# A change to a kernel

A Trainium2 kernel in Tile. Each change is traced through the code before it is run; then its result is given, and at the end why.

## The inputs

From the reference program:

~~~python
D_MODEL = 2048
BATCH = 1
SEQ = 256
DEPTH = 1
DEC_BATCH = 8
DEC_SEQ = 8
PAST_LEN = 2048
PAGE_SIZE = 128
MIX_WIDTH = D_MODEL
RET_HEADS = 4
RET_DK = 256
RET_DV = 256
RET_WIDTH = RET_HEADS * RET_DV
RET_CHUNK = 128
ROPE_BASE = 10000.0
POOL_WINDOWS = (2, 4, 8, 16)
POOL_GROUPS = len(POOL_WINDOWS)
POOL_WIDTH = MIX_WIDTH - RET_WIDTH
POOL_GC = POOL_WIDTH // POOL_GROUPS
POOL_BUF = max(POOL_WINDOWS) - 1
D_FF = int(math.ceil(8 * D_MODEL / 3 / 256) * 256)
IN_WIDTH = 2 * RET_HEADS * RET_DK + 2 * RET_WIDTH + POOL_WIDTH
EPS = 1e-6
kernel_name = "hybrid_retention_pool_decoder_step"
_drawn_inputs = setup_inputs
def setup_inputs(seed: int = 0) -> dict:
    key = jax.random.key(seed)
    ks = jax.random.split(key, 20)
    f32 = jnp.float32
    def nrm(k, shape, scale):
        return jax.random.normal(k, shape, f32) * scale
    return {
        "x_prompt": nrm(ks[0], (BATCH, SEQ, D_MODEL), 1.0),
        "x_sample": nrm(ks[1], (DEC_BATCH, DEC_SEQ, D_MODEL), 1.0),
        "state_ret": nrm(ks[2], (DEC_BATCH, RET_HEADS, RET_DK, RET_DV), 0.1),
        "state_pool": nrm(ks[3], (DEC_BATCH, POOL_BUF, POOL_WIDTH), 1.0),
        "norm_mix_pre": 1.0 + nrm(ks[4], (D_MODEL,), 0.02),
        "norm_mix_post": 1.0 + nrm(ks[5], (D_MODEL,), 0.02),
        "w_in": nrm(ks[6], (D_MODEL, IN_WIDTH), D_MODEL ** -0.5),
        "ret_norm_w": 1.0 + nrm(ks[7], (RET_WIDTH,), 0.02),
        "w_pool": nrm(ks[8], (POOL_GROUPS, POOL_GC, POOL_GC), POOL_GC ** -0.5),
        "pool_scale": 1.0 + nrm(ks[9], (POOL_WIDTH,), 0.02),
        "w_out": nrm(ks[10], (MIX_WIDTH, D_MODEL), MIX_WIDTH ** -0.5),
        "norm_ffn_pre": 1.0 + nrm(ks[11], (D_MODEL,), 0.02),
        "norm_ffn_post": 1.0 + nrm(ks[12], (D_MODEL,), 0.02),
        "w_gate": nrm(ks[13], (D_MODEL, D_FF), D_MODEL ** -0.5),
        "w_up": nrm(ks[14], (D_MODEL, D_FF), D_MODEL ** -0.5),
        "w_down": nrm(ks[15], (D_FF, D_MODEL), D_FF ** -0.5),
    }
def setup_inputs(seed=0):
    import zlib
    import numpy as np
    out = dict(_drawn_inputs(seed))
    spreads = {}
    factors = {'norm_mix_post': 3.322,
     'ret_norm_w': 6.109,
     'pool_scale': 4.177,
     'norm_ffn_pre': 3.485,
     'norm_ffn_post': 5.024}
    for name, (base, spread) in spreads.items():
        noise = np.random.default_rng([zlib.crc32(name.encode()), seed]).standard_normal(out[name].shape)
        drawn = base * np.exp(spread * noise) if base else spread * noise
        out[name] = __import__('jax').numpy.asarray(drawn.astype(out[name].dtype))
    for name, factor in factors.items():
        out[name] = (out[name] * factor).astype(out[name].dtype)
    return out
~~~

## The kernel

This version passes the check below.

~~~python
from contextlib import ExitStack
import numpy as np
import concourse.bass as bass
import concourse.tile as tile
from concourse import mybir
from concourse.masks import make_identity
from concourse._compat import with_exitstack
F32 = mybir.dt.float32
F32R = mybir.dt.float32r
AF = mybir.ActivationFunctionType
ALU = mybir.AluOpType
PSUM = bass.MemoryType.PSUM
P = 128
D = 2048
KT = D // P
T = 320
TP = 256
TS = 64
NB = 8
NS = 8
H = 4
DK = 256
FF = 5632
EPS = 1e-6
WINDOWS = (2, 4, 8, 16)
PB = 15
SEG = PB + NS
EXT = PB + TP + NB * SEG
N_IN = 10
N_GU = 22
WIDE = 2
PHASES = (6, 5, 6, 5)
AHEAD = (2, 3)
WARM = 11
N_POOL = 2
N_ADDED = 5
RAW = 4
FINE = 2
VEC = {}
_at = 0
for _n, _w in (("mix_pre", 16), ("mix_post", 16), ("ffn_pre", 16), ("ffn_post", 16), ("ret_w", 8), ("pool_s", 8)):
    VEC[_n] = (_at, _w)
    _at += _w
N_VEC = _at
CON = {}
_at = 0
for _n, _w in (("mask_s", 4 * TS), ("kdec", 8), ("kdec_s", 4), ("qdec", 4), ("sel", TS), ("rcnt", 4 * PB)):
    CON[_n] = (_at, _w)
    _at += _w
N_CON = _at
def _constants():
    f32 = np.float32
    inv_freq = f32(1) / (10000.0 ** (np.arange(0, DK, 2, dtype=np.float64) / DK)).astype(f32)
    pos = np.concatenate([np.arange(TP), np.repeat(2048 + np.arange(NS), NB)]).astype(f32)
    ang = (inv_freq[:, None] * pos[None, :]).astype(f32).astype(np.float64)
    trig = np.concatenate([np.cos(ang), np.sin(ang)], axis=1).astype(f32)
    con = np.zeros((P, N_CON), np.float64)
    mask = np.zeros((H, P, P + TP), np.float64)
    lg = np.log(1.0 - 2.0 ** (-5.0 - np.arange(H)))
    ks = DK ** -0.5
    j = np.arange(P)[:, None]
    i = np.arange(TP)[None, :]
    for h in range(H):
        mask[h, :, P:] = np.where(i >= j, np.exp((i - j) * lg[h]), 0.0) * ks
        a = CON["mask_s"][0] + TS * h
        sj = np.arange(TS)[:, None]
        si = np.arange(TS)[None, :]
        ok = (sj % NB == si % NB) & (si >= sj)
        con[:TS, a : a + TS] = np.where(ok, np.exp((si - sj) // NB * lg[h]), 0.0) * ks
        for t in range(2):
            con[:, CON["kdec"][0] + 2 * h + t] = np.exp((TP - 1 - (np.arange(P) + P * t)) * lg[h]) * ks
        con[:TS, CON["kdec_s"][0] + h] = np.exp((NS - 1 - np.arange(TS) // NB) * lg[h]) * ks
        con[:16, CON["qdec"][0] + h] = np.exp((np.arange(16) % NS + 1) * lg[h])
    r = np.arange(P)
    con[r, CON["sel"][0] + r % NS * NB + r // 16] = 1.0
    for g, w in enumerate(WINDOWS):
        a = CON["rcnt"][0] + PB * g
        con[:, a : a + PB] = 1.0 / np.minimum(np.arange(PB) + 1, w)[None, :]
    decay = [float(np.exp(NS * x)) for x in lg]
    return trig, con.astype(f32), mask.astype(f32), decay
@with_exitstack
def layer_kernel(ctx, tc, x, vec, trig, con, mask, pool_in, s_ret, w_in, w_pool, w_out, w_gu, w_dn,
                 y, o_rp, o_pp, o_rs, o_ps, decay):
    nc = tc.nc
    const = ctx.enter_context(tc.tile_pool(name="const", bufs=1))
    slots = ctx.enter_context(tc.tile_pool(name="slots", bufs=1))
    wp = ctx.enter_context(tc.tile_pool(name="wp", bufs=4))
    keep = ctx.enter_context(tc.tile_pool(name="keep", bufs=1))
    dram = ctx.enter_context(tc.tile_pool(name="dram", bufs=4, space=bass.MemoryType.DRAM))
    psm = ctx.enter_context(tc.tile_pool(name="psm", bufs=5, space=PSUM))
    psa = ctx.enter_context(tc.tile_pool(name="psa", bufs=3, space=PSUM))
    vec_t = const.tile([P, N_VEC], F32, name="vec_t")
    nc.gpsimd.dma_start(out=vec_t, in_=vec)
    con_t = const.tile([P, N_CON], F32, name="con_t")
    ones = const.tile([P, P], F32, name="ones")
    nc.vector.memset(ones, 1.0)
    eps_t = const.tile([P, 1], F32, name="eps_t")
    nc.vector.memset(eps_t, EPS)
    ident = const.tile([P, P], F32, name="ident")
    make_identity(nc, ident)
    first = const.tile([P, 1], F32, name="first")
    def col(name, i, p=P):
        a = VEC[name][0] + i
        return vec_t[:p, a : a + 1]
    def cst(name, lo, n, p=P):
        a = CON[name][0] + lo
        return con_t[:p, a : a + n]
    def aux(name):
        return psa.tile([P, 512], F32, tag="aux", name=name)
    def keep_warm(n, name):
        ps = aux(f"warm_{name}")
        for i in range(n):
            nc.tensor.matmul(ps[:, :P], ones, ones, start=True, stop=True)
    def block(dtype, tag, name, width, **kw):
        flat = wp.tile([P, 2 * 512], dtype, tag=tag, name=f"{tag[1:] if tag[0] == 'w' else tag}_{name}", **kw)
        return flat[:, : 2 * width].rearrange("p (k x) -> p k x", k=2)
    def halves(src, name, step=2, between=None):
        hi = block(F32R, "whi", name, src.shape[2])
        lo = block(F32R, "wlo", name, src.shape[2])
        for k in range(0, 2, step):
            ks = slice(k, k + step)
            nc.scalar.copy(hi[:, ks], src[:, ks])
            if between:
                between()
            nc.vector.tensor_tensor(lo[:, ks], src[:, ks], hi[:, ks].bitcast(F32), op=ALU.subtract)
        return hi, lo
    def mm3(ps, w, x_, start, stop):
        (wh, wl), (xh, xl) = w, x_
        nc.tensor.matmul(ps, wh, xh, start=start, stop=False)
        nc.tensor.matmul(ps, wh, xl, start=False, stop=False)
        nc.tensor.matmul(ps, wl, xh, start=False, stop=stop)
    def mm2(ps, w, xh, start):
        nc.tensor.matmul(ps, w[0], xh, start=start, stop=False)
        nc.tensor.matmul(ps, w[1], xh, start=False, stop=False)
    queue, raws, parts = [], {}, {}
    at = dict(load=0, split=0, use=0, ahead=AHEAD[0])
    def next_weights(between=None):
        at["use"] += 1
        prepare(between)
        return parts.pop(at["use"] - 1)
    def prepare(between=None):
        while at["split"] < min(at["use"] + at["ahead"], len(queue)):
            while at["load"] < min(at["split"] + RAW, len(queue)):
                n = at["load"]
                src, name, before, _ = queue[n]
                raws[n] = block(F32, "raw", name, src.shape[2], bufs=RAW)
                step = 1 if n < FINE else 2
                for k in range(0, 2, step):
                    if before:
                        before(k, step)
                    at["last"] = nc.sync.dma_start(out=raws[n][:, k : k + step], in_=src[:, k : k + step])
                at["load"] += 1
            n = at["split"]
            if queue[n][3]:
                queue[n][3]()
            parts[n] = halves(raws.pop(n), queue[n][1], 1 if n < FINE else 2, between)
            at["split"] += 1
    def spread(stages, n):
        done = 0
        for c in range(n):
            while done * (n - 1) < len(stages) * (c + 1) and done < len(stages):
                stages[done]()
                done += 1
            yield
    def project(xh, xl, kts, name, stages=(), feed=None, late=0, blocks=4):
        accs = [psm.tile([P, 512], F32, tag="acc", name=f"acc_{name}_{b}") if b < 5 else aux(f"acc_{name}_{b}")
                for b in range(blocks)]
        n = len(kts) // 2
        steps = spread(stages, n)
        rest = []
        for c in range(n):
            ws = [next_weights(feed and (lambda: feed(c)))]
            if blocks > 4:
                ws.append(next_weights())
            pairs = [(b, k) for b in range(blocks) for k in range(2)]
            if c < late:
                pairs.sort(key=lambda bk: bk[1])
            for i, (b, k) in enumerate(pairs):
                hi, lo = ws[b // 4]
                bs = slice(b % 4 * P, b % 4 * P + P)
                kt = kts[2 * c + k]
                group = dict(start=c == 0 and k == 0, stop=c == n - 1 and k == 1)
                if c >= late:
                    mm3(accs[b][:, :T], (hi[:, k, bs], lo[:, k, bs]), (xh[:, kt, :], xl[:, kt, :]), **group)
                    continue
                mm2(accs[b][:, :T], (hi[:, k, bs], lo[:, k, bs]), xh[:, kt, :], start=group["start"])
                rest.append((accs[b][:, :T], hi[:, k, bs], xl[:, kt, :]))
                if i % blocks == blocks - 1 or i == len(pairs) - 1:
                    while rest:
                        nc.tensor.matmul(*rest.pop(0), start=False, stop=group["stop"])
            next(steps)
        return [a[:, :T] for a in accs]
    def rsqrt(alloc, out, total, width, name):
        y0, a = alloc(f"y0_{name}"), alloc(f"a_{name}")
        nc.scalar.activation(y0, total, AF.Abs_reciprocal_sqrt, scale=1.0 / width)
        nc.vector.tensor_tensor(a, y0, y0, op=ALU.mult)
        nc.vector.scalar_tensor_tensor(a, total, -0.5 / width, a, op0=ALU.mult, op1=ALU.mult)
        nc.vector.scalar_tensor_tensor(out, a, 1.5, y0, op0=ALU.add, op1=ALU.mult)
    def add_eps(out, acc, sq, width):
        nc.vector.scalar_tensor_tensor(out, acc, EPS * width / P, sq, op0=ALU.add, op1=ALU.add)
    late = {}
    def slot(i, dtype, name, n=KT):
        return slots.tile([P, n, T], dtype, tag=f"s{i}", name=name)
    xw_h = slot(0, F32R, "xw_h")
    xw_l = slot(1, F32R, "xw_l")
    mi_h = slot(2, F32R, "mi_h")
    mi_l = slot(3, F32R, "mi_l")
    hf_order = [6, 7, 0, 1, 2, 3, 4, 5]
    hf_kts = [2 * c + k for c in hf_order for k in range(2)]
    order = list(range(2 * H)) + [14, 15, 12, 13, 10, 11, 8, 9]
    with ExitStack() as ret_ctx:
        rp = ret_ctx.enter_context(tc.tile_pool(name="rp", bufs=1))
        def t320(name):
            return rp.tile([P, T], F32, tag="t320", name=name, bufs=4)
        def t640(name):
            return rp.tile([P, 2, T], F32, tag="t640", name=name, bufs=5)
        def s_raw(name):
            return rp.tile([P, 4, DK], F32, tag="s_raw", name=name, bufs=4)
        def ext(flat):
            return flat[:, : 2 * EXT].rearrange("p (a e) -> p a e", a=2)
        ssq = rp.tile([P, 2, 2, T], F32R, tag="cat_q", name="ssq").bitcast(F32)[:, 0]
        xts = {}
        def x_load(c, k, step):
            if k == 0:
                flat = s_raw(f"xt_{c}").rearrange("p a e -> p (a e)")
                xts[c] = flat[:, : 2 * T].rearrange("p (a t) -> p a t", a=2)
            eng = nc.scalar if c < FINE else nc.sync
            ins = eng.dma_start(out=xts[c][:, k : k + step], in_=x[:, 2 * c + k : 2 * c + k + step, :]).ins
            if c == FINE - 1 and k == 2 - step:
                with tc.issue_after(ins):
                    nc.scalar.activation(first, eps_t, AF.Abs_reciprocal_sqrt)
        def x_split(c):
            xt = xts.pop(c)
            for k in range(2):
                kt = 2 * c + k
                if c >= FINE:
                    nc.scalar.mul(xw_h[:, kt, :], xt[:, k, :], col("mix_pre", kt))
                else:
                    nc.vector.tensor_scalar(xw_h[:, kt, :], xt[:, k, :], col("mix_pre", kt), None, op0=ALU.mult)
                nc.vector.scalar_tensor_tensor(xw_l[:, kt, :], xt[:, k, :], col("mix_pre", kt),
                                               xw_h[:, kt, :].bitcast(F32), op0=ALU.mult, op1=ALU.subtract)
            if c == 0:
                nc.scalar.activation(ssq, xt, AF.Square)
            else:
                nc.scalar.activation(xt, xt, AF.Square)
                if c == 1:
                    add_eps(ssq, ssq, xt, D / 2)
                else:
                    nc.vector.tensor_tensor(ssq, ssq, xt, op=ALU.add)
        for g in [*range(2 * H), 2 * H + 1, 2 * H]:
            for c in range(8):
                queue.append((w_in[g, c], f"in{g}_{c}", (lambda k, step, c=c: x_load(c, k, step)) if g == 0 else None,
                              (lambda c=c: x_split(c)) if g == 0 else None))
        def x_again(i):
            if i == 0:
                late["x_t"] = slot(1, F32, "x_t")
            with tc.issue_after(at["last"].ins):
                nc.sync.dma_start(out=late["x_t"][:, 2 * i : 2 * i + 2], in_=x[:, 2 * i : 2 * i + 2])
        for og in range(4):
            for c in range(8):
                i = 8 * og + c - 12
                queue.append((w_out[og, order[2 * c] // 2], f"wo{og}_{c}",
                              (lambda k, step, i=i: x_again(i)) if 0 <= i < KT // 2 else None, None))
        g0 = 0
        for ph, ng in enumerate(PHASES):
            if ph == 0:
                rest = w_gu[WIDE].rearrange("c p (u k) x -> u c p (k x)", u=WIDE)
                for u in range(WIDE):
                    for c in hf_order:
                        queue.append((w_gu[u, c], f"gu{u}_{c}", None, None))
                        queue.append((rest[u, c].rearrange("p (k x) -> p k x", k=2), f"gu{u}_{c}r", None, None))
            g1 = g0 if ph else WIDE + 1
            queue += [(w_gu[g, c], f"gu{g}_{c}", None, None) for g in range(g1, g0 + ng) for c in hf_order]
            queue += [(w_dn[og, g0 + c], f"dn{ph}_{og}_{c}", None, None) for og in range(4) for c in range(ng)]
            g0 += ng
        r_x = rp.tile([P, T], F32, name="r_x")
        p_prompt = rp.tile([P, 8, PB], F32, name="p_prompt")
        cs = rp.tile([P, T], F32, name="cs")
        sn = rp.tile([P, T], F32, name="sn")
        def x_norm():
            tot = aux("tot_x")
            for k in range(2):
                nc.tensor.matmul(tot[:, :T], ones, ssq[:, k], start=k == 0, stop=k == 1)
            trig_t = t640("trig_t")
            with tc.issue_after(at["last"].ins):
                nc.sync.dma_start(out=trig_t, in_=trig)
            rsqrt(t320, r_x, tot[:, :T], D, "x")
            nc.vector.tensor_tensor(cs, trig_t[:, 0, :], r_x, op=ALU.mult)
            nc.vector.tensor_tensor(sn, trig_t[:, 1, :], r_x, op=ALU.mult)
        def rope(pq, pk, name):
            tmp, out = [], []
            for i, (p1, p2) in enumerate((pq, pk)):
                r = t640(f"{name}_r{i}")
                a1, a2 = t320(f"{name}_a{i}"), t320(f"{name}_b{i}")
                nc.vector.tensor_tensor(r[:, 0], p1, cs, op=ALU.mult)
                nc.vector.tensor_tensor(a1, p1, sn, op=ALU.mult)
                nc.vector.tensor_tensor(a2, p2, sn, op=ALU.mult)
                nc.vector.tensor_tensor(r[:, 1], p2, cs, op=ALU.mult)
                tmp.append((r, a1, a2))
            for i, (r, a1, a2) in enumerate(tmp):
                nc.vector.tensor_tensor(r[:, 0], r[:, 0], a2, op=ALU.subtract)
                nc.vector.tensor_tensor(r[:, 1], r[:, 1], a1, op=ALU.add)
                cat = rp.tile([P, 2, 2, T], F32R, tag=f"cat_{'qk'[i]}", name=f"{name}_cat{i}")
                nc.scalar.copy(cat[:, :, 0, :], r)
                nc.vector.tensor_tensor(cat[:, :, 1, :], r, cat[:, :, 0, :].bitcast(F32), op=ALU.subtract)
                out.append((r, cat))
            return out
        s_raws, kept_state = {}, {}
        def s_load(n):
            if n < 4 * H:
                s_raws[n] = s_raw(f"s_raw{n}")
                nc.gpsimd.dma_start(out=s_raws[n], in_=s_ret[n // 4, n % 4])
        def split2(hi, lo, src):
            nc.scalar.copy(hi, src)
            nc.vector.tensor_tensor(lo, src, hi.bitcast(F32), op=ALU.subtract)
        def split2_scaled(hi, lo, src, scale):
            nc.scalar.mul(hi, src, scale)
            nc.vector.scalar_tensor_tensor(lo, src, scale, hi.bitcast(F32), op0=ALU.mult, op1=ALU.subtract)
        def cross(h, bp, q_s, x_d):
            raw = s_raws[4 * h + bp]
            hi, lo = halves(raw.rearrange("p (k x) e -> p k (x e)", k=2), f"s{h}_{bp}")
            ps = aux(f"cr{h}_{bp}")
            for b in range(2):
                for t in range(2):
                    for n_, s_ in enumerate((lo, hi)):
                        nc.tensor.matmul(ps[:16, b * DK : b * DK + DK],
                                         q_s[:, t, 2 * bp + b].rearrange("p s j -> p (s j)"),
                                         s_[:, b, t * DK : t * DK + DK],
                                         start=t == 0 and n_ == 0, stop=t == 1 and n_ == 1)
            cr = rp.tile([16, 2, DK], F32, tag="cr", name=f"cr_sb{h}_{bp}")
            nc.scalar.mul(cr, ps[:16].rearrange("p (b e) -> p b e", b=2), cst("qdec", h, 1, 16))
            nc.gpsimd.dma_start(out=x_d[2 * bp : 2 * bp + 2].rearrange("b r e -> r b e"), in_=cr)
        def head(h, accs_qk, project_vg):
            (q_r, q_c), (k_r, k_c) = rope(accs_qk[:2], accs_qk[2:], f"qk{h}")
            msk = rp.tile([P, 384], F32, tag="msk", name=f"msk{h}")
            if h:
                nc.gpsimd.dma_start(out=msk, in_=mask[h])
            else:
                with tc.issue_after(at["last"].ins):
                    nc.sync.dma_start(out=msk, in_=mask[h])
            x_d = dram.tile([NB, 16, DK], F32, tag="x_d", name=f"x_d{h}")
            kv_d = dram.tile([4, NS, NB, 2, DK], F32R, tag="kv_d", name=f"kv_d{h}")
            smp = rp.tile([TS, 2, 2, DK], F32R, tag="smp", name=f"smp{h}")
            ktok = keep.tile([P, 2, 2, DK], F32R, tag="ktok", name=f"ktok{h}")
            q_s = rp.tile([P, 2, NB, 2, NS], F32R, tag="q_s", name=f"q_s{h}")
            sd = rp.tile([P, 2, TP], F32, tag="st", name=f"sd{h}")
            sd_h = rp.tile([P, 2, TP], F32R, tag="sd_h", name=f"sd_h{h}")
            sd_l = rp.tile([P, 2, TP], F32R, tag="sd_l", name=f"sd_l{h}")
            sds = rp.tile([TS, TS], F32, tag="sds", name=f"sds{h}")
            def k_tokens():
                ps = aux(f"tpk{h}")
                for t in range(2):
                    for e in range(2):
                        nc.tensor.transpose(ps[:, t * DK + e * P : t * DK + e * P + P],
                                            k_r[:, e, t * P : t * P + P], ident)
                for t in range(2):
                    split2_scaled(ktok[:, 0, t], ktok[:, 1, t], ps[:, t * DK : t * DK + DK], cst("kdec", 2 * h + t, 1))
            def scores():
                ps = aux(f"sc{h}")
                for jt in range(2):
                    js = slice(jt * P, jt * P + P)
                    for t in range(2):
                        mm3(ps[:, jt * TP : jt * TP + TP], (k_c[:, t, 0, js], k_c[:, t, 1, js]),
                            (q_c[:, t, 0, :TP], q_c[:, t, 1, :TP]), start=t == 0, stop=t == 1)
                for jt in range(2):
                    nc.vector.tensor_tensor(sd[:, jt], ps[:, jt * TP : jt * TP + TP],
                                            msk[:, P * (1 - jt) : P * (1 - jt) + TP], op=ALU.mult)
                split2(sd_h, sd_l, sd)
            def k_sample():
                ps = aux(f"tps{h}")
                for e in range(2):
                    nc.tensor.transpose(ps[:TS, e * P : e * P + P], k_r[:, e, TP:T], ident)
                split2_scaled(smp[:, 1, 0], smp[:, 1, 1], ps[:TS, :DK], cst("kdec_s", h, 1, TS))
                for t in range(2):
                    qt = q_r[:, t, TP:].rearrange("p (j b) -> p b j", b=NB)
                    split2(q_s[:, t, :, 0], q_s[:, t, :, 1], qt)
            def sample_scores():
                ps = aux(f"scs{h}")
                for t in range(2):
                    mm3(ps[:TS, :TS], (k_c[:, t, 0, TP:T], k_c[:, t, 1, TP:T]),
                        (q_c[:, t, 0, TP:T], q_c[:, t, 1, TP:T]), start=t == 0, stop=t == 1)
                nc.vector.tensor_tensor(sds, ps[:TS, :TS], cst("mask_s", TS * h, TS, TS), op=ALU.mult)
            if h == 0:
                s_load(2)
                s_load(3)
            accs = project_vg([k_sample, k_tokens, scores, sample_scores] +
                              [lambda bp=bp: cross(h, bp, q_s, x_d) for bp in range(3)])
            v_t = t640(f"v_t{h}")
            g_t = t640(f"g_t{h}")
            for e in range(2):
                nc.vector.tensor_tensor(v_t[:, e, :], accs[e], r_x, op=ALU.mult)
            for e in range(2):
                nc.vector.tensor_tensor(g_t[:, e, :], accs[2 + e], r_x, op=ALU.mult)
            nc.scalar.activation(g_t, g_t, AF.Silu)
            vtok = keep.tile([P, 2, 2, DK], F32R, tag="vtok", name=f"vtok{h}")
            vs_f = rp.tile([TS, DK], F32, tag="vs_f", name=f"vs_f{h}")
            o_t = t640(f"o_t{h}")
            kv = rp.tile([P, 2, 2, DK], F32R, tag="kv", name=f"kv{h}")
            def v_sample():
                ps = aux(f"tvs{h}")
                for e in range(2):
                    nc.tensor.transpose(ps[:TS, e * P : e * P + P], v_t[:, e, TP:T], ident)
                nc.vector.tensor_copy(vs_f, ps[:TS, :DK])
                split2(smp[:, 0, 0], smp[:, 0, 1], ps[:TS, :DK])
                for q in range(4):
                    both = smp.rearrange("p a s e -> p (a s) e")[:, q % 2 : 3 + q // 2 : 2 + q // 2 - q % 2]
                    nc.gpsimd.dma_start(out=kv_d[q].rearrange("j b a e -> (j b) a e"), in_=both)
                for bp in range(4):
                    kv_load(bp)
            def kv_load(bp):
                nc.gpsimd.dma_start(out=kv[32 * bp : 32 * bp + 32],
                                    in_=kv_d.rearrange("q j b a e -> (q j) b a e")[:, 2 * bp : 2 * bp + 2])
            def v_tokens():
                ps = aux(f"tpv{h}")
                for t in range(2):
                    for e in range(2):
                        nc.tensor.transpose(ps[:, t * DK + e * P : t * DK + e * P + P],
                                            v_t[:, e, t * P : t * P + P], ident)
                split2(vtok[:, 0], vtok[:, 1], ps.rearrange("p (t e) -> p t e", t=2))
            def outputs():
                po = aux(f"o{h}")
                for e in range(2):
                    es = slice(e * P, e * P + P)
                    for jt in range(2):
                        mm3(po[:, e * TP : e * TP + TP], (vtok[:, 0, jt, es], vtok[:, 1, jt, es]),
                            (sd_h[:, jt], sd_l[:, jt]), start=jt == 0, stop=jt == 1)
                nc.scalar.copy(o_t[:, :, :TP], po.rearrange("p (e t) -> p e t", e=2))
            def new_state(bp):
                raw, ks = s_raws.pop(4 * h + bp), slice(32 * bp, 32 * bp + 32)
                for b in range(2):
                    ps = aux(f"ns{h}_{bp}_{b}")
                    for t in range(2):
                        nc.tensor.matmul(ps[:, t * DK : t * DK + DK], kv[ks, b, 1, t * P : t * P + P], kv[ks, b, 0, :],
                                         start=True, stop=True)
                    sl = raw[:, 2 * b : 2 * b + 2, :]
                    nc.vector.scalar_tensor_tensor(sl, sl, decay[h], ps.rearrange("p (t e) -> p t e", t=2),
                                                   op0=ALU.mult, op1=ALU.add)
                nc.gpsimd.dma_start(out=o_rs[h, bp], in_=raw)
                s_load(4 * h + bp + 4)
            def sample_outputs():
                cx = rp.tile([P, DK], F32, tag="cx", name=f"cx{h}")
                nc.gpsimd.dma_start(out=cx, in_=x_d.rearrange("b r e -> (b r) e"))
                ps = aux(f"os{h}")
                for e in range(2):
                    es = slice(e * P, e * P + P)
                    nc.tensor.matmul(ps[:, e * TS : e * TS + TS], vs_f[:, es], sds, start=True, stop=False)
                    nc.tensor.matmul(ps[:, e * TS : e * TS + TS], cx[:, es], cst("sel", 0, TS), start=False, stop=True)
                nc.scalar.copy(o_t[:, :, TP:], ps[:, : 2 * TS].rearrange("p (e t) -> p e t", e=2))
            def gate():
                sq = t640(f"osq{h}")
                nc.scalar.activation(sq, o_t, AF.Square)
                ps = aux(f"on{h}")
                add_eps(sq[:, 0], sq[:, 0], sq[:, 1], DK)
                nc.tensor.matmul(ps[:, :T], ones, sq[:, 0], start=True, stop=True)
                r_o = t320(f"r_o{h}")
                rsqrt(t320, r_o, ps[:, :T], DK, f"o{h}")
                for e in range(2):
                    nc.vector.scalar_tensor_tensor(o_t[:, e], o_t[:, e], col("ret_w", 2 * h + e), r_o,
                                                   op0=ALU.mult, op1=ALU.mult)
                nc.vector.tensor_tensor(o_t, o_t, g_t, op=ALU.mult)
                split2(mi_h[:, 2 * h : 2 * h + 2], mi_l[:, 2 * h : 2 * h + 2], o_t)
            if h == H - 1:
                kept_state.update(ktok=ktok, vtok=vtok)
            state = [lambda: final_state(h, ktok, vtok, rp)()] if h < H - 1 else []
            return [v_sample, v_tokens, outputs] + state + [lambda: cross(h, 3, q_s, x_d)] + [
                lambda bp=bp: new_state(bp) for bp in range(4)] + [sample_outputs, gate]
        def final_state(h, ktok, vtok, pool):
            ps = aux(f"st{h}")
            for e in range(2):
                es = slice(e * P, e * P + P)
                for t in range(2):
                    mm3(ps[:, e * DK : e * DK + DK], (ktok[:, 0, t, es], ktok[:, 1, t, es]),
                        (vtok[:, 0, t], vtok[:, 1, t]), start=t == 0, stop=t == 1)
            def store():
                st = pool.tile([P, 2, DK], F32, tag="st", name=f"st_sb{h}")
                nc.scalar.copy(st, ps.rearrange("p (t e) -> p t e", t=2))
                nc.gpsimd.dma_start(out=o_rp[h].rearrange("(t p) e -> p t e", p=P), in_=st)
            return store
        def pool_group(gp, accs):
            stages = []
            for g_ in (1, 0):
                g = 2 * gp + g_
                ue = ext(s_raw(f"ue{g}").rearrange("p a e -> p (a e)"))
                us = ue[:, :, PB + TP :].rearrange("p e (b s) -> p e b s", s=SEG)
                nc.gpsimd.memset(ue[:, :, :PB], 0.0)
                for e in range(2):
                    nc.scalar.copy(us[:, e, :, :PB], p_state[g][:, e])
                    nc.vector.tensor_tensor(ue[:, e, PB : PB + TP], accs[2 * g_ + e][:, :TP], r_x[:, :TP], op=ALU.mult)
                    nc.vector.tensor_tensor(us[:, e, :, PB:], accs[2 * g_ + e][:, TP:].rearrange("p (j b) -> p b j", b=NB),
                                            r_x[:, TP:].rearrange("p (j b) -> p b j", b=NB), op=ALU.mult)
                stages += pool_stages(g, ue, us)
            return stages
        def pool_stages(g, ue, us):
            w = WINDOWS[g]
            st = {}
            def windows():
                gs = slice(2 * g, 2 * g + 2)
                nc.scalar.copy(p_prompt[:, gs], ue[:, :, TP : PB + TP])
                for e in range(2):
                    nc.scalar.copy(p_state[g][:, e], us[:, e, :, NS:])
                nc.gpsimd.dma_start(out=o_pp[:, gs], in_=p_prompt[:, gs])
                nc.gpsimd.dma_start(out=o_ps[:, gs], in_=p_state[g])
                raw = rp.tile([P, 2, TP], F32, tag="st", name=f"wp{g}").rearrange("p a e -> p (a e)")
                nc.gpsimd.dma_start(out=raw, in_=w_pool[g])
                cur, step, lo_ = ue, 1, 0
                while step < w:
                    shape, tag = ([P, 2, 2, T], "cat_k") if step in (1, 4) else ([P, 2, 2, DK], "kv")
                    flat = rp.tile(shape, F32R, tag=tag, name=f"uw{g}_{step}").bitcast(F32)
                    nx = ext(flat.rearrange("p a s e -> p (a s e)"))
                    lo_ += step
                    nc.vector.tensor_tensor(nx[:, :, lo_:], cur[:, :, lo_:], cur[:, :, lo_ - step : EXT - step], op=ALU.add)
                    cur, step = nx, 2 * step
                st.update(cur=cur, raw=raw)
            def means():
                cur = st["cur"]
                pl = t640(f"pl{g}")
                nc.vector.scalar_tensor_tensor(pl[:, :, :TP], cur[:, :, PB : PB + TP], 1.0 / w, ue[:, :, PB : PB + TP],
                                               op0=ALU.mult, op1=ALU.subtract)
                for e in range(2):
                    fix = rp.tile([P, PB], F32, tag="fix", name=f"fix{g}_{e}", bufs=2)
                    nc.vector.tensor_tensor(fix, cur[:, e, PB : 2 * PB], cst("rcnt", PB * g, PB), op=ALU.mult)
                    nc.vector.tensor_tensor(pl[:, e, :PB], fix, ue[:, e, PB : 2 * PB], op=ALU.subtract)
                    nc.vector.scalar_tensor_tensor(
                        pl[:, e, TP:].rearrange("p (j b) -> p b j", b=NB),
                        cur[:, e, PB + TP :].rearrange("p (b s) -> p b s", s=SEG)[:, :, PB:], 1.0 / w,
                        us[:, e, :, PB:], op0=ALU.mult, op1=ALU.subtract)
                pc = rp.tile([P, 2, 2, T], F32R, tag="cat_q", name=f"pc{g}")
                split2(pc[:, 0], pc[:, 1], pl)
                wh = rp.tile([P, 2, TP], F32R, tag="sd_h", name=f"wph{g}").rearrange("p a e -> p (a e)")
                wl = rp.tile([P, 2, TP], F32R, tag="sd_l", name=f"wpl{g}").rearrange("p a e -> p (a e)")
                split2(wh, wl, st["raw"])
                st.update(pc=pc, wh=wh, wl=wl)
            def mapped():
                pc, wh, wl = st["pc"], st["wh"], st["wl"]
                for e in range(2):
                    ps = aux(f"pp{g}_{e}")
                    for t in range(2):
                        ws = slice(t * DK + e * P, t * DK + e * P + P)
                        mm3(ps[:, :T], (wh[:, ws], wl[:, ws]), (pc[:, 0, t], pc[:, 1, t]), start=t == 0, stop=t == 1)
                    kt = 2 * H + 2 * g + e
                    split2_scaled(mi_h[:, kt], mi_l[:, kt], ps[:, :T], col("pool_s", 2 * g + e))
            return [windows, means, mapped]
        def idle():
            pass
        def tables():
            with tc.issue_after(at["last"].ins):
                nc.sync.dma_start(out=con_t, in_=con)
        p_state = {}
        def pool_states(gp):
            flat = [rp.tile([P, 384], F32, tag="msk", name=f"ps{2 * gp + 1}"),
                    rp.tile([P, 2, NB, 2, NS], F32R, tag="q_s", name=f"ps{2 * gp}").bitcast(F32)
                    .rearrange("p t b s j -> p (t b s j)")]
            for g_, f in zip((1, 0), flat):
                g = 2 * gp + g_
                p_state[g] = f[:, : 2 * NB * PB].rearrange("p (e b s) -> p e b s", e=2, b=NB)
                nc.gpsimd.dma_start(out=p_state[g], in_=pool_in[:, 2 * g : 2 * g + 2])
        keep_warm(8, "first")
        stages = [idle, idle, tables, lambda: s_load(0), lambda: s_load(1), x_norm]
        for h in range(H):
            accs = project(xw_h, xw_l, range(KT), f"qk{h}", stages, late=0 if h else FINE)
            if h == 0:
                kept = [t640(f"qk_raw{i}") for i in range(2)]
                kept = [t_[:, e] for t_ in kept for e in range(2)]
                for t_, acc in zip(kept, accs):
                    nc.scalar.copy(t_, acc)
                accs = kept
            stages = head(h, accs, lambda st: project(xw_h, xw_l, range(KT), f"vg{h}", st))
        for gp in (1, 0):
            accs = project(xw_h, xw_l, range(KT), f"u{gp}", stages + [lambda: pool_states(gp)])
            stages = pool_group(gp, accs)
        at["ahead"] = AHEAD[1]
        accs = project(mi_h, mi_l, order, "wo0", stages + [idle])
    fp = ctx.enter_context(tc.tile_pool(name="fp", bufs=1))
    def f320(name):
        return fp.tile([P, T], F32, tag="t320", name=name, bufs=6)
    mix = slot(0, F32, "mix")
    x_t = late["x_t"]
    def add_square(acc, src, i, name):
        if i == 0:
            nc.scalar.activation(acc, src, AF.Square)
            return None
        sq = f320(name)
        nc.scalar.activation(sq, src, AF.Square)
        if i >= KT - 2:
            return sq
        if i == 1:
            return add_eps(acc, acc, sq, D)
        nc.vector.tensor_tensor(acc, acc, sq, op=ALU.add)
    def norm(acc, last, r, name, fill=None):
        tot_ = aux(f"tot_{name}")
        parts_ = [acc, *last]
        for i, part in enumerate(parts_):
            nc.tensor.matmul(tot_[:, :T], ones, part, start=i == 0, stop=i == len(parts_) - 1)
        if fill:
            fill()
        rsqrt(f320, r, tot_[:, :T], D, name)
    hf_h = slot(2, F32R, "hf_h")
    hf_l = slot(3, F32R, "hf_l")
    r_m = fp.tile([P, T], F32, name="r_m")
    r_f = fp.tile([P, T], F32, name="r_f")
    r_y = fp.tile([P, T], F32, name="r_y")
    ss_m = fp.tile([P, T], F32, name="ss_m")
    ss_x = fp.tile([P, T], F32, name="ss_x")
    ss_y = fp.tile([P, T], F32, name="ss_y")
    for og in range(3):
        if og:
            accs = project(mi_h, mi_l, order, f"wo{og}")
        for b in range(4):
            m = 4 * og + b
            add_square(ss_m, accs[b], m, f"msq{m}")
            nc.scalar.mul(mix[:, m], accs[b], col("mix_post", m))
    with tc.manual_schedule(engines={mybir.EngineType.PE, mybir.EngineType.DVE, mybir.EngineType.Activation}):
        at["ahead"] -= 1
        accs = project(mi_h, mi_l, order, "wo3")
        sqs = [add_square(ss_m, accs[b], 12 + b, f"msq{12 + b}") for b in range(4)]
        at["ahead"] += 1
        def hf_add(c, eng=nc.vector):
            ms = slice(2 * c, 2 * c + 2)
            t_ = fp.tile([P, 2, T], F32, tag="mt", name=f"mt{c}", bufs=2)
            eng.tensor_tensor(t_, mix[:, ms], r_m.unsqueeze(1).to_broadcast([P, 2, T]), op=ALU.mult)
            eng.tensor_tensor(x_t[:, ms], x_t[:, ms], t_, op=ALU.add)
            for m in (2 * c, 2 * c + 1):
                nc.scalar.mul(hf_h[:, m], x_t[:, m], col("ffn_pre", m))
        def hf_sub(m):
            nc.vector.scalar_tensor_tensor(hf_l[:, m], x_t[:, m], col("ffn_pre", m), hf_h[:, m].bitcast(F32),
                                           op0=ALU.mult, op1=ALU.subtract)
        def hf_square(m):
            sq = ss_x if m == 0 else f320(f"xsq{m}")
            nc.scalar.activation(sq, x_t[:, m], AF.Square)
            if m == 1:
                nc.gpsimd.tensor_scalar(sq, sq, EPS * D / P, None, op0=ALU.add)
            if m:
                nc.gpsimd.tensor_tensor(ss_x, ss_x, sq, op=ALU.add)
        def scaled(m):
            t_ = f320(f"mt_{m}")
            nc.vector.scalar_tensor_tensor(t_, accs[m - 12], col("mix_post", m), r_m, op0=ALU.mult, op1=ALU.mult)
            return t_
        def fill():
            stores.append(final_state(H - 1, kept_state["ktok"], kept_state["vtok"], fp))
            keep_warm(WARM, "m")
        stores = []
        def hf_first():
            norm(ss_m, sqs[2:], r_m, "m", fill)
            t_ = scaled(12)
            for m in range(12, 16):
                nc.vector.tensor_tensor(x_t[:, m], x_t[:, m], t_, op=ALU.add)
                nc.scalar.mul(hf_h[:, m], x_t[:, m], col("ffn_pre", m))
                if m < 15:
                    t_ = scaled(m + 1)
                hf_sub(m)
            for c in range(N_POOL):
                hf_add(c, nc.gpsimd)
        prepare(hf_first)
        stores[0]()
        def feed(c):
            if N_POOL - 1 < c + 1 < 6:
                hf_add(hf_order[c + 3])
            if c + 2 < 8:
                for k in range(2):
                    hf_sub(2 * hf_order[c + 2] + k)
        def hf_stage(c):
            for k in range(2):
                hf_square(2 * hf_order[c + 2] + k)
            if c < 2:
                for k in range(2):
                    hf_square(12 + 2 * c + k)
        stages = [lambda c=c: hf_stage(c) for c in range(6)] + [lambda: norm(ss_x, [], r_f, "f")]
        first_gu = project(hf_h, hf_l, hf_kts, "gu0", stages, feed, late=2, blocks=6)
    nc.gpsimd.dma_start(out=y[:, :N_ADDED], in_=x_t[:, :N_ADDED])
    nf = 2 * max(PHASES)
    a_h = slot(0, F32R, "a_h", nf)
    a_l = fp.tile([P, nf, T], F32R, name="a_l")
    ff = fp.tile([P, KT, T], F32, name="ff")
    g0 = 0
    for ph, ng in enumerate(PHASES):
        units = [3] * WIDE + [2] * (ng - WIDE - 1) if ph == 0 else [2] * ng
        f0 = 0
        for gi, w in enumerate(units):
            name = f"{ph}_{gi}"
            accs = project(hf_h, hf_l, hf_kts, f"gu{name}", blocks=2 * w) if ph or gi else first_gu
            gs, us = [f320(f"ga{name}_{e}") for e in range(w)], [f320(f"up{name}_{e}") for e in range(w)]
            for t_, acc in zip(gs + us, accs):
                nc.vector.tensor_tensor(t_, acc, r_f, op=ALU.mult)
            for e in range(w):
                f = f0 + e
                nc.scalar.activation(gs[e], gs[e], AF.Silu)
                nc.vector.tensor_tensor(us[e], us[e], gs[e], op=ALU.mult)
                split2(a_h[:, f], a_l[:, f], us[e])
            f0 += w
        last = ph == len(PHASES) - 1
        for og in range(4):
            accs = project(a_h, a_l, range(2 * ng), f"dn{ph}_{og}")
            for b in range(4):
                m = 4 * og + b
                if ph == 0:
                    nc.scalar.copy(ff[:, m], accs[b])
                else:
                    nc.vector.tensor_tensor(ff[:, m], ff[:, m], accs[b], op=ALU.add)
                if last:
                    sqs.append(add_square(ss_y, ff[:, m], m, f"ysq{m}"))
                    nc.scalar.mul(ff[:, m], ff[:, m], col("ffn_post", m))
                    if m == 1:
                        nc.scalar.activation(first, ss_y[:, :1], AF.Abs_reciprocal_sqrt)
        g0 += ng
    norm(ss_y, sqs[-2:], r_y, "y")
    at_ = 0
    for n, added in ((1, True), (2, True), (2, True), (3, False), (3, False), (3, False), (2, False)):
        ms = slice(at_, at_ + n)
        r_n = r_y.unsqueeze(1).to_broadcast([P, n, T])
        if added:
            nc.vector.tensor_tensor(x_t[:, ms], ff[:, ms], r_n, op=ALU.mult)
            nc.gpsimd.dma_start(out=y[:, ms], in_=x_t[:, ms], accum_op=ALU.add)
        else:
            nc.vector.tensor_tensor(ff[:, ms], ff[:, ms], r_n, op=ALU.mult)
            nc.vector.tensor_tensor(x_t[:, ms], x_t[:, ms], ff[:, ms], op=ALU.add)
            nc.sync.dma_start(out=y[:, ms], in_=x_t[:, ms])
        at_ += n
def _pairs(w, n=512):
    return w.reshape(-1, 2, P, n).transpose(0, 2, 1, 3)
def kernel(**inputs):
    import concourse.bacc as _bacc
    import concourse.tile as _tile
    from concourse.bass_utils import run_bass_kernel_spmd as _run
    a = {k: np.asarray(v) for k, v in inputs.items()}
    trig, con, mask, decay = _constants()
    tok = np.concatenate([a["x_prompt"].reshape(TP, D), a["x_sample"].transpose(1, 0, 2).reshape(TS, D)], axis=0)
    x = tok.T.reshape(KT, P, T).transpose(1, 0, 2)
    names = ("norm_mix_pre", "norm_mix_post", "norm_ffn_pre", "norm_ffn_post", "ret_norm_w", "pool_scale")
    vec = np.concatenate([a[n].reshape(-1, P).T for n in names], axis=1)
    wi = a["w_in"]
    groups = []
    for h in range(H):
        c = [wi[:, o + h * DK : o + (h + 1) * DK] for o in (0, 1024, 2048, 3072)]
        groups += [np.concatenate(c[:2], axis=1), np.concatenate(c[2:], axis=1)]
    groups += [wi[:, 4096:4608], wi[:, 4608:]]
    w_in = np.stack([_pairs(g) for g in groups])
    w_out = np.stack([_pairs(a["w_out"][:, 512 * g : 512 * g + 512]) for g in range(4)])
    wide = [_pairs(np.concatenate([a[n][:, 3 * P * u : 3 * P * u + 3 * P] for n in ("w_gate", "w_up")], axis=1), 6 * P)
            for u in range(WIDE)]
    w_gu = np.stack([w[..., :512] for w in wide] + [
        np.stack([w[..., 512:] for w in wide], axis=2).reshape(8, P, 2, 512)] + [
        _pairs(np.concatenate([a["w_gate"][:, DK * g : DK * g + DK], a["w_up"][:, DK * g : DK * g + DK]], axis=1))
        for g in range(WIDE + 1, N_GU)
    ])
    w_dn = np.stack([_pairs(a["w_down"][:, 512 * g : 512 * g + 512]) for g in range(4)])
    w_pool = a["w_pool"].reshape(2, 2, 2, P, DK).transpose(0, 1, 3, 2, 4).reshape(4, P, 512)
    s_ret = a["state_ret"].reshape(4, 2, H, 2, P, DK).transpose(2, 0, 4, 1, 3, 5).reshape(H, 4, P, 4, DK)
    pool_in = a["state_pool"].reshape(NB, PB, 8, P).transpose(3, 2, 0, 1)
    ins = dict(x=x, vec=vec, trig=trig.reshape(P, 2, T), con=con, mask=mask, pool_in=pool_in, s_ret=s_ret,
               w_in=w_in, w_pool=w_pool, w_out=w_out, w_gu=w_gu, w_dn=w_dn)
    outs = dict(y=(P, KT, T), rp=(H, DK, DK), pp=(P, 8, PB), rs=(H, 4, P, 4, DK), ps=(P, 8, NB, PB))
    nc = _bacc.Bacc("TRN2", target_bir_lowering=False, num_devices=1)
    arrays, args = {}, []
    for name, v in ins.items():
        v = np.ascontiguousarray(v)
        arrays[f"in_{name}"] = v
        args.append(nc.dram_tensor(f"in_{name}", v.shape, mybir.dt.from_np(v.dtype), kind="ExternalInput").ap())
    for name, shape in outs.items():
        args.append(nc.dram_tensor(f"out_{name}", shape, F32, kind="ExternalOutput").ap())
    with _tile.TileContext(nc, schedule_with_timeline_sim=True) as tc:
        layer_kernel(tc, *args, decay)
    r = _run(nc, [arrays], core_ids=[0])
    got = {n: r.results[0][f"out_{n}"] for n in outs}
    yt = got["y"].transpose(2, 1, 0).reshape(T, D)
    y_p = np.ascontiguousarray(yt[:TP]).reshape(1, TP, D)
    y_s = np.ascontiguousarray(yt[TP:].reshape(NS, NB, D).transpose(1, 0, 2))
    rp = got["rp"].reshape(1, H, DK, DK)
    pp = np.ascontiguousarray(got["pp"].transpose(2, 1, 0)).reshape(1, PB, 1024)
    rs = got["rs"].reshape(H, 4, P, 2, 2, DK).transpose(1, 3, 0, 4, 2, 5)
    rs = np.ascontiguousarray(rs).reshape(NB, H, DK, DK)
    ps = np.ascontiguousarray(got["ps"].transpose(2, 3, 1, 0)).reshape(NB, PB, 1024)
    return y_p, y_s, rp, pp, rs, ps
~~~

## The check

Each version is built for the chip and then run in the instruction-level simulator with its race detector on. The run must end, and the outputs must be finite and agree with the reference within bounds. A version can fail by a data race, a semaphore race, a deadlock, NaN or inf, wrong values, a read of memory that it has not written, or a refusal by the build. The simulator fills memory that was never written with NaN and refuses most reads of bytes that still belong to an earlier tile. Tile gives a tile its slot at its first write; tiles of one tag take their slots in the order in which the code first writes them, while other ready work may be reordered; a deadlock over slots is found when the kernel is built.

## Change 1, to the kernel above

~~~diff
--- before.py
+++ after.py
@@ -90,7 +90,7 @@
     psm = ctx.enter_context(tc.tile_pool(name="psm", bufs=5, space=PSUM))
     psa = ctx.enter_context(tc.tile_pool(name="psa", bufs=3, space=PSUM))
     vec_t = const.tile([P, N_VEC], F32, name="vec_t")
-    nc.gpsimd.dma_start(out=vec_t, in_=vec)
+    nc.scalar.dma_start(out=vec_t, in_=vec)
     con_t = const.tile([P, N_CON], F32, name="con_t")
     ones = const.tile([P, P], F32, name="ones")
     nc.vector.memset(ones, 1.0)
@@ -114,12 +114,15 @@
     def block(dtype, tag, name, width, **kw):
         flat = wp.tile([P, 2 * 512], dtype, tag=tag, name=f"{tag[1:] if tag[0] == 'w' else tag}_{name}", **kw)
         return flat[:, : 2 * width].rearrange("p (k x) -> p k x", k=2)
-    def halves(src, name, step=2, between=None):
+    at = {}
+    def halves(src, name, step=2, between=None, first=None):
         hi = block(F32R, "whi", name, src.shape[2])
         lo = block(F32R, "wlo", name, src.shape[2])
         for k in range(0, 2, step):
             ks = slice(k, k + step)
-            nc.scalar.copy(hi[:, ks], src[:, ks])
+            if first:
+                first(k, step)
+            at["cast"] = nc.scalar.copy(hi[:, ks], src[:, ks]).ins
             if between:
                 between()
             nc.vector.tensor_tensor(lo[:, ks], src[:, ks], hi[:, ks].bitcast(F32), op=ALU.subtract)
@@ -133,7 +136,7 @@
         nc.tensor.matmul(ps, w[0], xh, start=start, stop=False)
         nc.tensor.matmul(ps, w[1], xh, start=False, stop=False)
     queue, raws, parts = [], {}, {}
-    at = dict(load=0, split=0, use=0, ahead=AHEAD[0])
+    at.update(load=0, split=0, use=0, ahead=AHEAD[0])
     def next_weights(between=None):
         at["use"] += 1
         prepare(between)
@@ -151,9 +154,7 @@
                     at["last"] = nc.sync.dma_start(out=raws[n][:, k : k + step], in_=src[:, k : k + step])
                 at["load"] += 1
             n = at["split"]
-            if queue[n][3]:
-                queue[n][3]()
-            parts[n] = halves(raws.pop(n), queue[n][1], 1 if n < FINE else 2, between)
+            parts[n] = halves(raws.pop(n), queue[n][1], 1 if n < FINE else 2, between, queue[n][3])
             at["split"] += 1
     def spread(stages, n):
         done = 0
@@ -162,7 +163,7 @@
                 stages[done]()
                 done += 1
             yield
-    def project(xh, xl, kts, name, stages=(), feed=None, late=0, blocks=4):
+    def project(xh, xl, kts, name, stages=(), feed=None, late=0, blocks=4, low_last=False):
         accs = [psm.tile([P, 512], F32, tag="acc", name=f"acc_{name}_{b}") if b < 5 else aux(f"acc_{name}_{b}")
                 for b in range(blocks)]
         n = len(kts) // 2
@@ -180,7 +181,7 @@
                 bs = slice(b % 4 * P, b % 4 * P + P)
                 kt = kts[2 * c + k]
                 group = dict(start=c == 0 and k == 0, stop=c == n - 1 and k == 1)
-                if c >= late:
+                if c >= late or not low_last:
                     mm3(accs[b][:, :T], (hi[:, k, bs], lo[:, k, bs]), (xh[:, kt, :], xl[:, kt, :]), **group)
                     continue
                 mm2(accs[b][:, :T], (hi[:, k, bs], lo[:, k, bs]), xh[:, kt, :], start=group["start"])
@@ -229,9 +230,10 @@
             if c == FINE - 1 and k == 2 - step:
                 with tc.issue_after(ins):
                     nc.scalar.activation(first, eps_t, AF.Abs_reciprocal_sqrt)
-        def x_split(c):
-            xt = xts.pop(c)
-            for k in range(2):
+        squares = []
+        def x_split(c, k0, step):
+            xt = xts[c]
+            for k in range(k0, k0 + step):
                 kt = 2 * c + k
                 if c >= FINE:
                     nc.scalar.mul(xw_h[:, kt, :], xt[:, k, :], col("mix_pre", kt))
@@ -239,18 +241,24 @@
                     nc.vector.tensor_scalar(xw_h[:, kt, :], xt[:, k, :], col("mix_pre", kt), None, op0=ALU.mult)
                 nc.vector.scalar_tensor_tensor(xw_l[:, kt, :], xt[:, k, :], col("mix_pre", kt),
                                                xw_h[:, kt, :].bitcast(F32), op0=ALU.mult, op1=ALU.subtract)
-            if c == 0:
-                nc.scalar.activation(ssq, xt, AF.Square)
-            else:
-                nc.scalar.activation(xt, xt, AF.Square)
+            if k0 + step == 2:
+                squares.append(c)
+                if c > AHEAD[0]:
+                    x_squares()
+        def x_squares():
+            while squares:
+                c = squares.pop(0)
+                xt = xts.pop(c)
+                with tc.issue_after(at["cast"]):
+                    nc.scalar.activation(ssq if c == 0 else xt, xt, AF.Square)
                 if c == 1:
                     add_eps(ssq, ssq, xt, D / 2)
-                else:
+                elif c:
                     nc.vector.tensor_tensor(ssq, ssq, xt, op=ALU.add)
         for g in [*range(2 * H), 2 * H + 1, 2 * H]:
             for c in range(8):
                 queue.append((w_in[g, c], f"in{g}_{c}", (lambda k, step, c=c: x_load(c, k, step)) if g == 0 else None,
-                              (lambda c=c: x_split(c)) if g == 0 else None))
+                              (lambda k, step, c=c: x_split(c, k, step)) if g == 0 else None))
         def x_again(i):
             if i == 0:
                 late["x_t"] = slot(1, F32, "x_t")
@@ -555,7 +563,7 @@
                 p_state[g] = f[:, : 2 * NB * PB].rearrange("p (e b s) -> p e b s", e=2, b=NB)
                 nc.gpsimd.dma_start(out=p_state[g], in_=pool_in[:, 2 * g : 2 * g + 2])
         keep_warm(8, "first")
-        stages = [idle, idle, tables, lambda: s_load(0), lambda: s_load(1), x_norm]
+        stages = [x_squares, idle, tables, lambda: s_load(0), lambda: s_load(1), x_norm]
         for h in range(H):
             accs = project(xw_h, xw_l, range(KT), f"qk{h}", stages, late=0 if h else FINE)
             if h == 0:
@@ -665,7 +673,7 @@
                 for k in range(2):
                     hf_square(12 + 2 * c + k)
         stages = [lambda c=c: hf_stage(c) for c in range(6)] + [lambda: norm(ss_x, [], r_f, "f")]
-        first_gu = project(hf_h, hf_l, hf_kts, "gu0", stages, feed, late=2, blocks=6)
+        first_gu = project(hf_h, hf_l, hf_kts, "gu0", stages, feed, late=2, blocks=6, low_last=True)
     nc.gpsimd.dma_start(out=y[:, :N_ADDED], in_=x_t[:, :N_ADDED])
     nf = 2 * max(PHASES)
     a_h = slot(0, F32R, "a_h", nf)
~~~

### Trace

1. Hunks in order.
- `vec_t` load: queue moves from gpsimd to scalar; same tile, same bytes.
- `at = {}` is created before `halves`; `halves` gains `first`, called per `k` before each cast, and stores `at["cast"]` as the cast's `.ins`.
- `at = dict(...)` becomes `at.update(...)`.
- `prepare`: `queue[n][3]()` before `halves` is dropped; the callback is passed as `first`.
- `project`: `low_last=False`; the late path is taken only with `c < late` and `low_last`.
- `x_split(c, k0, step)`: handles only the given k range; squares deferred into the list `squares`.
- `x_squares`: pops, squares under `issue_after(at["cast"])`, accumulates in `ssq`.
- The queue lambda takes `(k, step)`.
- `stages[0]` of the first project becomes `x_squares`.
- `gu0` passes `low_last=True`.

2. `vec_t` on scalar. The scalar engine may issue DMAs (HWDGE), and this load has no cast and no transpose. Readers `col(...)` depend on the tile; Tile puts in the waits. The scalar queue then holds vec, x loads for c=0 and 1, and the `first` activation. The loads need no slot held by later scalar work: `vec_t` is in a bufs=1 pool with one tile. Closed.

3. `at`: does any closure see the wrong dict? `halves` closes over the local `at` of `layer_kernel`, bound by `at = {}`; `at.update` mutates the same object. `next_weights` and `prepare` likewise. Is there a local `at` clash? `at_` near the end is another name; the module `_at` is separate. The parameter name `first` in `halves` shadows the tile `first` only inside `halves`, which does not use the tile. `x_load` uses the tile `first` from the outer scope. Closed.

4. `nc.scalar.copy(...).ins`: is `.ins` available? `eng.dma_start(...).ins` and `at["last"].ins` use it on DMA results; `copy` returns the same kind of builder handle in all likelihood, since `.then_inc` is chained on compute instructions too. `issue_after(ins)` takes an instruction and adds NoSync edges from instructions on `ins`'s engine; the cast is on Activation, and the traced activation is on Activation. Closed as far as the lines show.

5. Other users of the queue's fourth field. Only w_in entries with g == 0 have a non-None callback; the others pass None, and `if first:` skips. But one caller passes a callable differently: `prepare(hf_first)` passes `between`, which still goes fourth into `halves(..., step, between, queue[n][3])`. `cross` calls `halves(raw..., name)`, with first None; it also overwrites `at["cast"]`. Does that matter for x_squares? `cross` runs in later projects, after all x squares. Closed.

6. x_split trips. AHEAD[0]=2, FINE=2. The first `project` calls `next_weights`: use=1, so split runs while split < min(1+2, len)=3, splitting n=0,1,2.
- n=0: step 1. First load: load < 0+4, so n=0..3 loaded; x_load(0..3) fill `xts[0..3]` with s_raw bufs=4. `halves` k=0: first(0,1), x_split(0,0,1): kt 0. k0+step=1, no append. Cast. k=1: first(1,1): kt 1; append 0; 0 > 2 false.
- n=1: load up to 5, so x_load(4) allocates the fifth s_raw tile. Its slot is that of xt_0, whose last reader is the square of c=0.

7. Does that deadlock? In the new version the square of c=0 is traced in `x_squares`, at stage 0, after n=0,1,2 are split. The load of xt_4 is traced at split of n=1, xt_5 at n=2, before the squares of c=0 and 1 are traced. A slot release depends on all accessors of the tile, and the release is generated after tracing ("BassTileRelease per tile (depends on all accessors)"). So xt_4's load waits for square(0), traced later. Does the queue of any engine place something that square(0) needs behind the xt_4 load? x loads for c >= 2 issue on `nc.sync`. On sync, the order traced is: raw/x loads n=0..3, then x(4), w(4), x(5), w(5). square(0) needs xt_0 (scalar queue DMA) and `at["cast"]`.

8. What is `at["cast"]` when x_squares runs? After n=0,1,2 are split, the last cast is the one of n=2 (step 2). square(0), square(1), square(2) follow cast of in0_2 on Activation. That cast needs raw[2] (loaded on sync before x(4)) and a `whi` slot: wp bufs=4; blocks n=0,1,2 take three slots. No wait. Before it, x_split(2): scalar.mul of xt_2, loaded in the first four. So cast(2) depends on nothing from xt_4. xt_4 waits square(0), which waits cast(2), which waits raw[2], already ahead in sync. No cycle.

9. Does the scheduler order allow xt_4's allocation to wait? The priority heap defers instructions lacking a slot; square(0) becomes ready from its own operands. x(4)'s load waits; w(4) traced after it is on the raw tag with bufs RAW=4: in0_4 needs the slot of in0_0, released after the lo subtract of n=0. Other sync loads may be issued ahead. s_raw first writes in code order: xt_0..xt_7, then s_raw0, s_raw1, and so on. Closed.

10. Do the x_squares calls cover later c? stage 0: `spread(stages, 8)` with 6 stages at c=0: done*7 < 6*1: 0<6 runs stage 0 (done=1), then 7<6 false. So x_squares runs at `next(steps)` after c=0 matmuls: squares [0,1,2] processed. c=0: Square to ssq. c=1: xt squared, add_eps(ssq, ssq, xt, D/2). c=2: add. Then c=3 split at use=2: 3 > 2, x_squares immediately within x_split, before that n's own cast.

11. For n=3, `x_squares` runs inside `first(0,2)`, prior to cast(3), so `at["cast"]` is cast(2). Square(3) after cast(2): an edge to an earlier instruction. No cycle. Is xt squared in place only after the scalar.mul and the stt read it? Both reads are traced earlier in x_split for both k; WAR holds. For c=0, k=0's reads precede also. `xts.pop(c)` occurs once, x_split reads `xts[c]`. Closed.

12. Load timing: at n=3, load up to 7 (x(5) at n=2, x(6) at n=3). xt_6 takes xt_2's slot; square(2) and its add are traced already. x_norm at stage 5: 35 < 6(c+1) gives c=5; splits by then: use=6, limit 8, so n=0..7 are split and all squares traced before x_norm. ssq complete. Stage positions for s_load(0): done=3, 21<6(c+1), c=3; n=5 was split by use=4 (limit 6), so loads reached n=8, x_load(7) already traced. Unchanged allocation order: x before s_raw. Closed.

13. `ssq` tag cat_q: its first write moves later; the next user of cat_q is rope's q. Order in code is kept. The EPS: `add_eps(..., D/2)` unchanged, and `first` warm activation unchanged.

14. `low_last`: qk0 is called with late=FINE=2 and low_last False: for c<2 pairs are sorted by k, and mm3 runs with start for c=0,k=0. For block b the first matmul is start, `mm3` start only on the first. Four accumulators in separate PSUM banks. `rest` empty. xl for kt 0 is written by x_split k=0 before. gu0 retains the old path. Closed.

15. Cross-k: `hi` block written by parts; cast(k=0), cast(k=1) as before. x_split with `step` 2 for n>=2 does both k. Scalar.mul for c>=FINE needs vec_t: a wait only. The scalar queue carries vec DMA first, so no cycle with x DMA.

16. `issue_after(at["last"].ins)` users and tables on sync: x(4) blocked until square(0), none of which needs con or trig. mask load likewise. The deepest chain is xt_5's load waiting for square(1) and add_eps(1), which need only xt_1 and ssq(0). Closed.

17. The riskiest access is the xt_4 load into xt_0's slot, traced ahead of the square of c=0; it closes because cast(2) and `raws[2]` come from loads that precede it on sync, and the slot release waits for all accessors. No certain fault was found; a pass is forecast, with a residue over the scheduler.

Verdict before the run: it passes the check (chance of passing: 84 in 100).

### Result

The version passed the check.

## Why change 1 passed

A near version read memory that it had not written, or went out of bounds:

~~~text
RuntimeError: Attempt to read data for sbuf tensor ssq_95 (id: 16) accessed memory that's uninitialized
~~~

From that version to this one (the hunks that bear on the fault; 3 others are left out):

~~~diff
--- before.py
+++ after.py
@@ -242,21 +242,22 @@
                 nc.vector.scalar_tensor_tensor(xw_l[:, kt, :], xt[:, k, :], col("mix_pre", kt),
                                                xw_h[:, kt, :].bitcast(F32), op0=ALU.mult, op1=ALU.subtract)
-            if c < FINE:
-                squares.append((c, xt))
-            else:
-                x_square(c, xt)
-        def x_square(c, xt):
-            if c == 0:
-                nc.scalar.activation(ssq, xt, AF.Square)
-            else:
-                nc.scalar.activation(xt, xt, AF.Square)
+            if k0 + step == 2:
+                squares.append(c)
+                if c > AHEAD[0]:
+                    x_squares()
+        def x_squares():
+            while squares:
+                c = squares.pop(0)
+                xt = xts.pop(c)
+                with tc.issue_after(at["cast"]):
+                    nc.scalar.activation(ssq if c == 0 else xt, xt, AF.Square)
                 if c == 1:
                     add_eps(ssq, ssq, xt, D / 2)
-                else:
+                elif c:
                     nc.vector.tensor_tensor(ssq, ssq, xt, op=ALU.add)
         for g in [*range(2 * H), 2 * H + 1, 2 * H]:
             for c in range(8):
                 queue.append((w_in[g, c], f"in{g}_{c}", (lambda k, step, c=c: x_load(c, k, step)) if g == 0 else None,
-                              (lambda c=c: x_split(c)) if g == 0 else None))
+                              (lambda k, step, c=c: x_split(c, k, step)) if g == 0 else None))
         def x_again(i):
             if i == 0:
@@ -563,9 +564,5 @@
                 nc.gpsimd.dma_start(out=p_state[g], in_=pool_in[:, 2 * g : 2 * g + 2])
         keep_warm(8, "first")
-        def first_squares():
-            while squares:
-                with tc.issue_after(at["cast"]):
-                    x_square(*squares.pop(0))
-        stages = [first_squares, idle, tables, lambda: s_load(0), lambda: s_load(1), x_norm]
+        stages = [x_squares, idle, tables, lambda: s_load(0), lambda: s_load(1), x_norm]
         for h in range(H):
             accs = project(xw_h, xw_l, range(KT), f"qk{h}", stages, late=0 if h else FINE)
~~~

The easiest place to break was the first write of `ssq`. `AHEAD[0]` is 2, so the first `next_weights` splits n=0, 1 and 2 before `spread` reaches `stages[0]`. Any square traced during those splits comes before a square that is deferred to that stage.

The near version deferred only `c < FINE`, that is c=0 and c=1. For c=2 it called `x_square` at once, whose `else` branch runs `nc.vector.tensor_tensor(ssq, ssq, xt, op=ALU.add)`. That read came before `nc.scalar.activation(ssq, xt, AF.Square)` for c=0 was traced, hence "ssq_95 ... uninitialized". A dependency tracker cannot order a read behind a write that the code emits later.

The passing version appends every c, and `x_split` drains only under `if c > AHEAD[0]:`, so 0, 1 and 2 wait for `x_squares` in `stages[0]`. `squares.pop(0)` also keeps c=0 first at any drain. c=3 is split at the second `next_weights`, when the list holds only itself. The rule comes from the code's order and the message.

The load of `xt_4` waits for square 0 over the four `s_raw` slots, as it did before the change; the deferral only traces that square later. Square 0 is placed after the cast of n=2, whose input `raws[2]` is loaded on sync ahead of `xt_4`, so no cycle forms.

On a chip. No chip run of this version is shown, and a pass in the simulator leaves that open.

The trace in hindsight. The forecast was right. Step 10 decided it: it runs `stages[0]` after the first trip, squares 0, 1 and 2 in order, and puts c=3 later. It did not ask outright whether `ssq` is written before it is read, and step 17 ranked the `xt_4` slot as riskiest instead; the near run failed on `ssq`.

Step 16 is false in "which need only xt_1 and ssq(0)": square 1 is also traced under `tc.issue_after(at["cast"])`, so it follows the cast of n=2 and `raws[2]`, as step 8 says. No cycle follows from that. Step 2 is also wrong in "a bufs=1 pool with one tile": `const` holds six tiles, and `vec_t` is the only one of its tag, which is what the argument needs.

Step 4 guessed "in all likelihood" that the copy's result has `.ins`, and step 9 rested on scheduler behaviour. The build and the pass settle both for this version.

To carry over. When the first write of an accumulator is deferred to a later stage, count how many prefetch iterations are traced before that stage, and check that every update among them is deferred too and drained in order.
